# A change to a kernel

A Trainium2 kernel in raw Bass. Each change is traced through the code before it is run; then its result is given, and at the end why.

## The inputs

From the reference program:

~~~python
D_MODEL = 1024
BATCH = 1
SEQ = 512
DEPTH = 2
N_A_LAYERS = DEPTH // 2
N_B_LAYERS = DEPTH - N_A_LAYERS
CONV_WIDTH = 31
D_FF = 2816
FFN_CONV_WIDTH = 3
N_HEADS = 8
HEAD_DIM = 64
V_DIM = 2 * HEAD_DIM
Q_BLOCK = 128
EPS = 1e-6
NEG_INF = -1e30
kernel_name = "yoco_conformer_diffattn_convffn"
_drawn_inputs = setup_inputs
def setup_inputs(seed: int = 0) -> dict:
    key = jax.random.key(seed)
    ks = iter(jax.random.split(key, 40))
    def nrm(shape, scale):
        return jax.random.normal(next(ks), shape, jnp.float32) * scale
    def gain(shape):
        return 1.0 + 0.05 * jax.random.normal(next(ks), shape, jnp.float32)
    na, nbl, d = N_A_LAYERS, N_B_LAYERS, D_MODEL
    qk_width = N_HEADS * 2 * HEAD_DIM
    v_width = N_HEADS * V_DIM
    return {
        "x": nrm((BATCH, SEQ, d), 1.0),
        "conv_norm_g": gain((na, d)),
        "conv_pw1_w": nrm((na, d, 2 * d), d ** -0.5),
        "conv_pw1_b": nrm((na, 2 * d), 0.02),
        "conv_dw_w": nrm((na, CONV_WIDTH, d), CONV_WIDTH ** -0.5),
        "conv_dw_b": nrm((na, d), 0.02),
        "conv_ln_g": gain((na, d)),
        "conv_ln_b": nrm((na, d), 0.02),
        "conv_pw2_w": nrm((na, d, d), d ** -0.5),
        "conv_pw2_b": nrm((na, d), 0.02),
        "kv_norm_g": gain((d,)),
        "w_k": nrm((d, qk_width), d ** -0.5),
        "w_v": nrm((d, v_width), d ** -0.5),
        "k_norm_g": gain((HEAD_DIM,)),
        "attn_norm_g": gain((nbl, d)),
        "w_q": nrm((nbl, d, qk_width), d ** -0.5),
        "q_norm_g": gain((nbl, HEAD_DIM)),
        "lambda_q1": nrm((nbl, HEAD_DIM), 0.1),
        "lambda_k1": nrm((nbl, HEAD_DIM), 0.1),
        "lambda_q2": nrm((nbl, HEAD_DIM), 0.1),
        "lambda_k2": nrm((nbl, HEAD_DIM), 0.1),
        "subln_g": gain((nbl, V_DIM)),
        "w_o": nrm((nbl, v_width, d), v_width ** -0.5),
        "ffn_norm_g": gain((DEPTH, d)),
        "ffn_w_in": nrm((DEPTH, d, 2 * D_FF), d ** -0.5),
        "ffn_dw_w": nrm((DEPTH, FFN_CONV_WIDTH, 2 * D_FF), FFN_CONV_WIDTH ** -0.5),
        "ffn_dw_b": nrm((DEPTH, 2 * D_FF), 0.02),
        "ffn_w_out": nrm((DEPTH, D_FF, d), D_FF ** -0.5),
    }
def setup_inputs(seed=0):
    import zlib
    import numpy as np
    out = dict(_drawn_inputs(seed))
    spreads = {}
    factors = {'conv_ln_b': 2.674,
     'k_norm_g': 3.409,
     'attn_norm_g': 3.393,
     'q_norm_g': 2.799,
     'lambda_k1': 4.885,
     'lambda_q2': 5.458,
     'lambda_k2': 8.0,
     'ffn_dw_b': 2.812}
    for name, (base, spread) in spreads.items():
        noise = np.random.default_rng([zlib.crc32(name.encode()), seed]).standard_normal(out[name].shape)
        drawn = base * np.exp(spread * noise) if base else spread * noise
        out[name] = __import__('jax').numpy.asarray(drawn.astype(out[name].dtype))
    for name, factor in factors.items():
        out[name] = (out[name] * factor).astype(out[name].dtype)
    return out
~~~

## The kernel

This version passes the check below. Parts that the changes do not touch are left out, as marked.

~~~python
import math
from contextlib import ExitStack, contextmanager
import numpy as np
import concourse.bass as bass
from concourse import mybir
F32 = mybir.dt.float32
F32R = mybir.dt.float32r
BF16 = mybir.dt.bfloat16
ALU = mybir.AluOpType
ACT = mybir.ActivationFunctionType
AX_X = mybir.AxisListType.X
P = 128
D = 1024
SEQ = 512
KT = D // P
TB = SEQ // P
TAPS = 31
D_FF = 2816
FT = D_FF // P
FTAPS = 3
HEADS = 8
HD = 64
VD = 2 * HD
EPS = 1e-6
NEG = -1e30
LAM_INIT = 0.8 - 0.6 * math.exp(-0.3)
RING = 2
SLOT = KT * 2 * P
TILE0 = 2
GROUPS = HEADS // 2
CHUNKS = [KT, KT, FT - 2 * KT]
DVE_TILES = [0, 1, 2, 3]
PE_TILES = [4, 5, 6, 7]
PHASES = 2
FIRST_PARAMS = 3 * KT
WARM = 14
OFFSETS = (TAPS + 1) // PHASES
BAND = (TAPS + 2) * HD
HALF_SEQ = SEQ // PHASES
PHASE_COLS = HALF_SEQ + OFFSETS - 1
BANDS = PHASES * len(PE_TILES)
PARAM_WIDTHS = [
    ("conv_norm_g", KT), ("pw1_b", 2 * KT), ("dw_w", KT * TAPS), ("dw_b", KT), ("ln_g", KT), ("ln_b", KT),
    ("pw2_b", KT), ("kv_norm_g", KT), ("attn_norm_g", KT), ("ffn_norm_g", 2 * KT), ("ffn_dw_w", 2 * 2 * FT * FTAPS),
    ("ffn_dw_b", 2 * 2 * FT), ("k_norm_g", 1), ("q_norm_g", 1), ("subln_g", 1),
]
PARAM_AT = {}
N_PARAMS = 0
for _name, _width in PARAM_WIDTHS:
    PARAM_AT[_name] = N_PARAMS
    N_PARAMS += _width
def unit_plan():
    first, widths = {}, []
    def phase(name, count, width=SLOT):
        first[name] = len(widths)
        widths.extend([width] * count)
    def ffn(layer):
        for c, tiles in enumerate(CHUNKS):
            phase(("in", layer, c), tiles)
            phase(("out", layer, c), KT // 2, tiles * 2 * P)
# ... lines 61 to 68 left out
FIRST, WIDTHS, STARTS = unit_plan()
UNITS = len(WIDTHS)
SETS = [[3], [2, 0], [1]]
ORDER = [b for blocks in SETS for b in blocks]
PLACE = {b: ORDER.index(b) for b in ORDER}
SET_OF = {b: n for n, blocks in enumerate(SETS) for b in blocks}
COLUMN = {3: 0, 2: 0, 0: 3 * P, 1: 0}
TRI = {b: b * (b + 1) // 2 * P for b in ORDER}
def component(h, n, c):
    return 8 * h + 2 * PLACE[SETS[n][0]] + (c + 1) * len(SETS[n])
SLOTS = [["turn K"], [], ["turn C"], ["turn Q"], ["output"], ["score A"], ["norm output"], ["score B"],
         [], ["turn A", "turn output"], ["score C"], ["turn B"]]
LATE = ("turn C", "output", "norm output", "turn output")
LEAD = 20
WO_PAIRS = [2, 3, 0, 1]
PART = 5
HELD = 6
FILL = {q: [("part",) + divmod(n, PART) for n in (2 * q, 2 * q + 1)] for q in range(10)}
# ... lines 87 to 90 left out
PART_ADDED = {3: 0, 5: 1, 8: 2, 10: 3}
LETTER = {"A": 0, "B": 1, "C": 2}
# ... lines 93 to 105 left out
class Own:
    def __init__(self, engine, semaphore):
        self.engine, self.semaphore, self.base, self.count = engine, semaphore, 0, 0
    def mark(self, instruction):
        instruction.then_inc(self.semaphore, 1)
        self.count += 1
        return self.count
    def wait(self, count):
        self.engine.wait_ge(self.semaphore, self.base + count)
    @contextmanager
    def loop(self, times, each):
        before = self.base + self.count
        with self.engine.Fori(0, times) as i:
            self.base, self.count = before + each * i, 0
            yield i
            assert self.count == each, (self.count, each)
        self.base, self.count = before + each * times, 0
def trunk(nc, x_t, stream, params, lambdas, out_t):
    with ExitStack() as ctx:
        def sb(name, shape, dtype=F32):
            return ctx.enter_context(nc.sbuf_tensor(name, shape, dtype))
        def sem(name):
            return ctx.enter_context(nc.semaphore(name))
        HOME = 2048
        top = -(-nc.sbuf_base // HOME) * HOME
        def put(name, at, shape, dtype=F32):
            size = 2 if dtype == BF16 else 4
            end = at + -(-math.prod(shape[1:]) * size // 64) * 64
            return nc.alloc_sbuf_tensor_at(name, shape, dtype, offset=at)[(slice(None),) * len(shape)], end
        x, at = put("x", top, [P, KT, SEQ])
        xg_hi, at = put("xg_hi", at, [P, KT, SEQ], F32R)
        xg_lo, at = put("xg_lo", at, [P, KT, SEQ], F32R)
        w_raw, at = put("w_raw", at, [P, RING, SLOT])
        w_hi, at = put("w_hi", at, [P, RING, SLOT], F32R)
        w_lo, at = put("w_lo", at, [P, RING, SLOT], F32R)
        wo_hi = xg_hi.rearrange("p (j k) s -> p j (k s)", j=2)
        wo_lo = xg_lo.rearrange("p (j k) s -> p j (k s)", j=2)
        par, at = put("par", at, [P, N_PARAMS])
        ident, at = put("ident", at, [P, P])
        ones, at = put("ones", at, [P, P])
        ident16, at = put("ident16", at, [P, P], BF16)
        mask16, at = put("mask16", at, [P, P], BF16)
        small, at = put("small", at, [P, 128])
        conv_area = -(-at // HOME) * HOME
        at = conv_area
        act_hi, at = put("act_hi", at, [P, KT, SEQ], F32R)
# ... lines 152 to 172 left out
        sq, at = put("sq", area, [P, 2, SEQ])
        sq_sum, at = put("sq_sum", at, [P, SEQ])
        rs, at = put("rs", at, [P, SEQ])
        ms, own_area = put("ms", at, [P, SEQ])
        UP = SEQ + FTAPS - 1
        ffn_u, at = put("ffn_u", own_area, [P, 4, UP])
        ffn_t, at = put("ffn_t", at, [P, 4, SEQ])
        CP = SEQ + TAPS - 1
        conv_u, at = put("conv_u", conv_area, [P, KT, CP])
        u2, at = put("u2", at, [P, BANDS, PHASE_COLS])
        assert at <= area
        conv_a, at = put("conv_a", own_area, [P, 2, SEQ])
        conv_b, at = put("conv_b", at, [P, SEQ])
        conv_c, at = put("conv_c", at, [P, KT, SEQ])
        ln_sq, at = put("ln_sq", at, [P, 2, SEQ])
        band_sb, at = put("band_sb", at, [P, 2 * SLOT])
        zeros = band_sb[:, 2 * SLOT - BAND:2 * SLOT]
        neg_mean = conv_a[:, 0, :]
        lam_in, at = put("lam_in", at, [P, 4, HD])
        lam_prod, at = put("lam_prod", at, [P, 2, HD])
        v_hi, at = put("v_hi", area, [P, 2, TB, 2 * VD], F32R)
        v_lo, at = put("v_lo", at, [P, 2, TB, 2 * VD], F32R)
        k_sb, at = put("k_sb", at, [P, 2, TB, 2 * P])
        q_sb, at = put("q_sb", at, [P, 2, TB, 2 * P])
        kq_sq, at = put("kq_sq", at, [P, TB, 2 * P])
        kT_hi, at = put("kT_hi", at, [P, SEQ], F32R)
        kT_lo, at = put("kT_lo", at, [P, SEQ], F32R)
        qT_hi, at = put("qT_hi", at, [P, SEQ], F32R)
        qT_lo, at = put("qT_lo", at, [P, SEQ], F32R)
        dT_hi, at = put("dT_hi", at, [P, 10 * P], F32R)
        dT_lo, at = put("dT_lo", at, [P, 10 * P], F32R)
        prob, at = put("prob", at, [P, 2, 2, SEQ])
        o_sb, at = put("o_sb", at, [P, TB, VD])
        bank = [ctx.enter_context(nc.psum_tensor(f"bank{n}", [P, SEQ], F32)) for n in range(8)]
        CONV = (4, 5, 6)
        BIAS = 3
        VAR = 0
        band = nc.dram_tensor("band", (len(PE_TILES), P, BAND), F32, kind="Internal").ap()
        NORM = 7
        WO_LAST = (4, 5, 6, 2)
# ... lines 213 to 216 left out
        w_in = [sem(f"w_in{n}") for n in range(RING)]
# ... lines 218 to 222 left out
        w_lo_done = sem("w_lo_done")
        tiles = sem("tiles")
# ... lines 225 to 247 left out
        c_sig = sem("c_sig")
        c_u = sem("c_u")
        pad_done = sem("pad_done")
        c_tap = sem("c_tap")
        c_done = sem("c_done")
        zeros_set = sem("zeros_set")
        band_zero = [sem(f"band_zero{n}") for n in range(2)]
        band_set = sem("band_set")
        band_in = [sem(f"band_in{n}") for n in range(4)]
        band_used = sem("band_used")
        band_out = sem("band_out")
        u_split = sem("u_split")
        bias_summed = sem("bias_summed")
        bias_mm = sem("bias_mm")
        mean_mm = sem("mean_mm")
# ... lines 263 to 296 left out
        def p(name, n=0, width=1):
            at = PARAM_AT[name] + n
            return par[:, bass.ds(at, width)]
        gains = {"conv": ("conv_norm_g", 0), "ffn0": ("ffn_norm_g", 0), "kqv": None, "ffn1": ("ffn_norm_g", KT)}
        row_gain = {FIRST["kqv"] + 3 * g + u: ("kv_norm_g", "attn_norm_g", "kv_norm_g")[u]
                    for g in range(GROUPS) for u in range(3)}
        XG = {"conv": 0, "ffn0": KT, "kqv": 2 * KT, "ffn1": 3 * KT}
        SQ = XG
        def band_slot(n):
            return n if n < 2 else 2 + n % 2
        def band_home(n):
            return w_raw[:, n, 0:SLOT] if n < 2 else band_sb[:, (n % 2) * SLOT:(n % 2 + 1) * SLOT]
        def band_count(n):
            return 32 if n < 2 else 32 * (n // 2)
        block = ctx.enter_context(nc.Block())
        @block.sync
        def _(sp):
            sp.dma_start(par[:, 0:FIRST_PARAMS], params[:, 0:FIRST_PARAMS]).then_inc(par_in, 16)
            sp.dma_start(w_raw[:, 0, 0:SLOT // 2], stream[:, 0:SLOT // 2]).then_inc(w_first, 16)
            for k in range(KT):
                sp.dma_start(x[:, k, :], x_t[k * P:(k + 1) * P, :]).then_inc(x_in[k], 16)
                if k == 1:
                    sp.dma_start(w_raw[:, 0, SLOT // 2:SLOT], stream[:, SLOT // 2:SLOT]).then_inc(w_in[0], 16)
            sp.dma_start(w_raw[:, 1, :], stream[:, STARTS[1]:STARTS[2]]).then_inc(w_in[1], 16)
            sp.dma_start(par[:, FIRST_PARAMS:N_PARAMS], params[:, FIRST_PARAMS:N_PARAMS]).then_inc(par_rest, 16)
            sp.dma_start(lam_in, lambdas).then_inc(lam_in_sem, 16)
            def fill(tile):
                sp.dma_start(bass.AP(band.tensor, tile * P * BAND, [[BAND, P], [1, BAND]]), zeros).then_inc(band_zero[tile // 2], 16)
            def load_band(n):
                tile, h = divmod(n, 2)
                for r in range(PHASES):
                    sp.dma_start(band_home(n)[r * HD:(r + 1) * HD, :],
                                 bass.AP(band.tensor, (tile * P + h * HD) * BAND + r * HD, [[BAND, HD], [1, SLOT]])
                                 ).then_inc(band_in[band_slot(n)], 16)
            def scatter(pair):
                sp.wait_ge(band_zero[pair], 32)
                for i in (2 * pair, 2 * pair + 1):
                    for h in range(2):
                        sp.dma_start(bass.AP(band.tensor, (i * P + h * HD) * BAND + HD, [[BAND + 1, HD], [HD, TAPS]]),
                                     bass.AP(params.tensor, h * HD * N_PARAMS + PARAM_AT["dw_w"] + PE_TILES[i] * TAPS,
                                             [[N_PARAMS, HD], [1, TAPS]]),
                                     allow_slow_non_contiguous=True).then_inc(band_set, 16)
            sp.wait_ge(zeros_set, 1)
            for n in range(RING, KT, RING):
                for j in range(RING):
                    sp.wait_ge(w_lo_done, n + j - RING + 1)
                    sp.dma_start(w_raw[:, j, :], stream[:, STARTS[n + j]:STARTS[n + j + 1]]).then_inc(w_in[j], 16)
                if n == RING:
                    for tile in range(len(PE_TILES)):
                        fill(tile)
                else:
                    scatter((n - 2 * RING) // RING)
            sp.wait_ge(band_set, 32 * len(PE_TILES))
            for n in range(2):
                sp.wait_ge(w_lo_done, KT - RING + n + 1)
                load_band(n)
            load_band(2)
            load_band(3)
            for n in range(4, BANDS):
                if n in (4, 5):
                    sp.wait_ge(band_used, n - 3)
                    sp.dma_start(w_raw[:, n % 2, :], stream[:, STARTS[KT + n % 2]:STARTS[KT + n % 2 + 1]]).then_inc(w_in[n % 2], 16)
                sp.wait_ge(band_used, n - 1)
                load_band(n)
            n = KT + RING
            while n < UNITS:
                width = WIDTHS[n]
                count = 1
                while n + count < UNITS and WIDTHS[n + count] == width and n + count != FIRST["wo"]:
                    count += 1
                if n == FIRST["wo"]:
                    for u, pair in enumerate(WO_PAIRS):
                        sp.wait_ge(w_lo_done, n + u - RING + 1)
                        sp.dma_start(w_raw[:, u % RING, :], stream[:, STARTS[n + pair]:STARTS[n + pair + 1]]
                                     ).then_inc(w_in[u % RING], 16)
                    n += len(WO_PAIRS)
                    continue
                assert n % RING == 0 and count % RING == 0
                with sp.Fori(0, count // RING) as i:
                    for j in range(RING):
                        sp.wait_ge(w_lo_done, n + j - RING + 1 + RING * i)
                        sp.dma_start(w_raw[:, j, 0:width],
                                     stream[:, bass.ds(STARTS[n] + j * width + RING * width * i, width)]
                                     ).then_inc(w_in[j], 16)
                n += count
            for k in range(KT):
                sp.wait_ge(x_new, 3 * KT + k + 1)
                sp.dma_start(out_t[k * P:(k + 1) * P, :], x[:, k, :]).then_inc(out_s, 16)
            sp.wait_ge(out_s, 16 * KT)
        @block.gpsimd
        def _(pool):
            own = Own(pool, pool_own)
            own.mark(pool.memset(ident[:, :], 0.0))
            own.mark(pool.memset(ident16[:, :], 0.0))
            n = own.mark(pool.memset(mask16[:, :], 0.0))
            own.wait(n)
            pool.affine_select(out=ident[:, :], in_=ident[:, :], compare_op=ALU.not_equal, fill=1.0, base=0,
                               pattern=[[-1, P]], channel_multiplier=1).then_inc(const_ready, 1)
            pool.affine_select(out=ident16[:, :], in_=ident16[:, :], compare_op=ALU.not_equal, fill=1.0, base=0,
                               pattern=[[-1, P]], channel_multiplier=1).then_inc(const_ready, 1)
            pool.affine_select(out=mask16[:, :], in_=mask16[:, :], compare_op=ALU.is_ge, fill=NEG, base=0,
                               pattern=[[-1, P]], channel_multiplier=1).then_inc(const_ready, 1)
            pool.memset(half[:, :], -0.5).then_inc(const_ready, 1)
            pool.wait_ge(const_ready, 4)
            pool.memset(zeros, 0.0).then_inc(zeros_set, 1)
            def sum_squares(stage):
                at = SQ[stage]
                for k in range(KT):
                    pool.wait_ge(sq_done, at + k + 1)
                    if k == 0:
                        pool.tensor_copy(sq_sum, sq[:, k % 2, :]).then_inc(sq_added, 1)
                    else:
                        pool.wait_ge(sq_added, 2 + at + k)
                        pool.tensor_tensor(sq_sum, sq_sum, sq[:, k % 2, :], ALU.add).then_inc(sq_added, 1)
            def power(out, in_, shape):
                return pool.tensor_tensor(out, in_, half.broadcast_to(shape), ALU.pow)
            sum_squares("ffn0")
            sum_squares("kqv")
            def dense(g, q):
                if g == GROUPS or q % 2 == 0:
                    return
                q //= 2
                if q in (5, 8):
                    u = q // 8
                    pool.wait_ge(kq_summed, 2 * g + u + 1)
                    own.wait(own.mark(pool.tensor_scalar(kq_scale, stat, 1.0 / HD, EPS, ALU.mult, ALU.add)))
                    own.wait(own.mark(power(kq_scale, kq_scale, [P, 4 * TB])))
                    by_block = kq_scale.rearrange("p (b c) -> p b c", c=4)
                    pool.tensor_tensor(by_block, by_block, rs_t.rearrange("p (b c) -> p b c", c=1).broadcast_to([P, TB, 4]),
                                       ALU.mult).then_inc(kq_rooted, 1)
            def step(h, name):
                if name == "output":
                    pool.wait_ge(o_squared, h + 1)
                    own.wait(own.mark(pool.tensor_scalar(o_in, o_ms, 1.0 / VD, EPS, ALU.mult, ALU.add)))
                    own.wait(own.mark(power(o_in, o_in, [P, TB])))
                    pool.tensor_tensor(o_scale, o_in, inv[:, h % 2, :, 0], ALU.mult).then_inc(o_root, 1)
            attention_schedule(dense, step)
        @block.scalar
        def _(act):
            places = iter(range(92, 108))
            def fetch_table(function):
                at = next(places)
                act.activation(small[:, at:at + 1], eps, function)
            def split_weights(n, j):
                act.wait_ge(w_in[j], (n - j) * (16 // RING) + 16)
                act.wait_ge(tiles, TILE0 + 2 * n - 2)
                act.activation(w_hi[:, j, :], w_raw[:, j, :], ACT.Copy).then_inc(w_hi_done, 1)
            def split_gained(n, parts):
                j = n % RING
                if 0 in parts:
                    act.wait_ge(w_in[j], (n - j) * (16 // RING) + 16)
                    act.wait_ge(tiles, TILE0 + 2 * n - 2)
                for k in (2 * part + i for part in parts for i in range(2)):
                    cols = slice(k * 2 * P, (k + 1) * 2 * P)
                    got = act.activation(w_hi[:, j, cols], w_raw[:, j, cols], ACT.Copy, scale=p(row_gain[n], k))
                    if k % 2:
                        got.then_inc(w_hi_part, 1)
            def xg_tile(stage, k, square=True):
                scale = p(gains[stage][0], gains[stage][1] + k) if gains[stage] else 1.0
                act.activation(xg_hi[:, k, :], x[:, k, :], ACT.Copy, scale=scale).then_inc(xg_hi_done, 1)
                if square:
                    act.wait_ge(sq_added, SQ[stage] + k + 1)
                    act.activation(sq[:, k % 2, :], x[:, k, :], ACT.Square).then_inc(sq_done, 1)
            def mean_square(stage_n):
                if stage_n:
                    fetch_table(ACT.Sqrt)
                act.wait_ge(norm_mm, stage_n + 1)
                act.activation(ms, bank[NORM][:, :], ACT.Sqrt, bias=eps, scale=1.0 / D).then_inc(norm_ms, 1)
                fetch_table(ACT.Silu if stage_n else ACT.Sigmoid)
            act.wait_ge(dve_const, 1)
            fetch_table(ACT.Sqrt)
            act.wait_ge(w_first, 16)
            act.activation(w_hi[:, 0, 0:SLOT // 2], w_raw[:, 0, 0:SLOT // 2], ACT.Copy).then_inc(w_first_hi, 1)
            act.wait_ge(par_in, 16)
            def first_square(k):
                act.wait_ge(sq_added, SQ["conv"] + k + 1)
                act.activation(sq[:, k % 2, :], x[:, k, :], ACT.Square).then_inc(sq_done, 1)
            squares = {4: (0, 1), 5: (2,), 6: (3,)}
            for k in range(KT):
                act.wait_ge(x_in[k], 16)
                xg_tile("conv", k, square=False)
                if k == 1:
                    act.wait_ge(w_in[0], 16)
                    act.activation(w_hi[:, 0, SLOT // 2:SLOT], w_raw[:, 0, SLOT // 2:SLOT], ACT.Copy).then_inc(w_hi_done, 1)
                for n in squares.get(k, ()):
                    first_square(n)
# ... lines 483 to 488 left out
            for m in range(KT):
                act.wait_ge(c_g, m + 1)
                act.activation(conv_a[:, 1, :], conv_a[:, 1, :], ACT.Sigmoid, bias=p("pw1_b", KT + m)).then_inc(c_sig, 1)
                if 0 < m < KT - 2:
                    split_weights(m + 2, m % RING)
                act.wait_ge(c_u, m + 1)
                if m in PE_TILES:
                    act.wait_ge(pad_done, 1)
                    n = 2 * (m - PE_TILES[0])
                    for h in range(2):
                        for r in range(PHASES):
                            got = act.activation(u2[r * HD:(r + 1) * HD, n + h, :],
                                                 conv_u[h * HD:(h + 1) * HD, m, r:CP:PHASES], ACT.Copy)
                    got.then_inc(u_split, 1)
                else:
                    act.activation(conv_c[:, m, :], conv_u[:, m, 0:SEQ], ACT.Identity, bias=p("dw_b", m),
                                   scale=p("dw_w", m * TAPS)).then_inc(c_tap, 1)
            for n in range(BANDS):
                tile, h = divmod(n, 2)
                act.wait_ge(band_used, n + 1)
                for e in range(PHASES):
                    got = act.activation(conv_c[h * HD:(h + 1) * HD, PE_TILES[tile], e:SEQ:PHASES],
                                         bank[CONV[n % len(CONV)]][(1 - e) * HD:(2 - e) * HD, 0:HALF_SEQ], ACT.Copy)
                got.then_inc(band_out, 1)
                if n in (2, 3):
                    split_weights(KT + n % 2, n % 2)
            fetch_table(ACT.Sqrt)
            for k in range(KT):
                act.wait_ge(xc_done, k + 1)
                if k >= 2:
                    act.wait_ge(var_mm, k - 1)
                act.activation(ln_sq[:, k % 2, :], conv_c[:, k, :], ACT.Square).then_inc(xc_sq, 1)
            act.wait_ge(var_mm, KT)
            act.activation(ms, bank[VAR][:, :], ACT.Sqrt, bias=eps, scale=1.0 / D).then_inc(var_ms, 1)
            fetch_table(ACT.Silu)
            for k in range(KT):
# ... lines 525 to 527 left out
                act.wait_ge(y_s, k + 1)
                act.activation(act_hi[:, k, :], conv_c[:, k, :], ACT.Copy).then_inc(a_hi_done, 1)
            def residual_units(first, count, stage, ahead=1):
                for u in range(count):
# ... lines 532 to 544 left out
            def split_rest(j):
                n = FIRST["in", 1, 0] + j
                act.wait_ge(tiles, TILE0 + 2 * n - 2)
                act.activation(w_hi[:, j, PART * 2 * P:SLOT], w_raw[:, j, PART * 2 * P:SLOT], ACT.Copy).then_inc(w_hi_done, 1)
            def projection_end():
                for k in range(KT):
                    act.wait_ge(x_new, SQ["ffn1"] - KT + k + 1)
                    if k == 0:
                        act.wait_ge(tiles, TILE0 + 2 * FIRST["wo"] + 2)
                    xg_tile("ffn1", k)
                    if k == 2:
                        split_rest(0)
                split_rest(1)
# ... lines 558 to 639 left out
            def d_hi(h, n):
                act.wait_ge(dt_done, 3 * h + n + 1)
                for b in SETS[n]:
                    w = (b + 1) * P
                    got = act.activation(dT_hi[:, TRI[b]:TRI[b] + w], bank[6][:, COLUMN[b]:COLUMN[b] + w], ACT.Copy)
                got.then_inc(dT_h, 1)
            def exps(h, n):
                for c in range(2):
                    act.wait_ge(m_done, component(h, n, c))
                    for b in SETS[n]:
                        w = (b + 1) * P
                        act.activation(prob[:, n % 2, c, COLUMN[b]:COLUMN[b] + w], bank[4 + c][:, COLUMN[b]:COLUMN[b] + w],
                                       ACT.Exp, bias=neg_max[:, 2 * b + c:2 * b + c + 1],
                                       accum_out=prob_sum[:, 2 * b + c:2 * b + c + 1]).then_inc(e_done, 1)
            def step(h, name):
                if name == "turn K":
                    act.wait_ge(turned, 2 * h + 1)
                    act.activation(kT_hi[:, :], bank[7][:, :], ACT.Copy, scale=p("k_norm_g")).then_inc(turned_hi, 1)
                elif name == "turn Q":
                    act.wait_ge(turned, 2 * h + 2)
                    act.activation(qT_hi[:, :], bank[6][:, :], ACT.Copy, scale=gq8).then_inc(turned_hi, 1)
                elif name == "output":
                    act.wait_ge(o_done, h + 1)
# ... lines 663 to 666 left out
                elif name == "turn output":
                    act.wait_ge(oT_done, h + 1)
                    act.activation(act_hi[:, h, :], bank[7][:, :], ACT.Copy, scale=gsub).then_inc(oT_h, 1)
                elif name.startswith("score"):
                    exps(h, LETTER[name[-1]])
# ... lines 672 to 677 left out
        def _(dve):
            own = Own(dve, dve_own)
            sub = ALU.subtract
            def split_weights(n, j):
                dve.wait_ge(w_hi_done, n + 1)
                dve.tensor_tensor(w_lo[:, j, :], w_raw[:, j, :], w_hi[:, j, :].bitcast(F32), sub).then_inc(w_lo_done, 1)
            def split_gained(n, parts):
                j = n % RING
                for k in (2 * part + i for part in parts for i in range(2)):
                    cols = slice(k * 2 * P, (k + 1) * 2 * P)
                    dve.wait_ge(w_hi_part, 4 * (n - FIRST["kqv"]) + k // 2 + 1)
                    got = dve.scalar_tensor_tensor(out=w_lo[:, j, cols], in0=w_raw[:, j, cols], scalar=p(row_gain[n], k),
                                                   in1=w_hi[:, j, cols].bitcast(F32), op0=ALU.mult, op1=sub)
                if k == KT - 1:
                    got.then_inc(w_lo_done, 1)
            def xg_lo_tile(stage, k):
                scale = p(gains[stage][0], gains[stage][1] + k) if gains[stage] else 1.0
                dve.wait_ge(xg_hi_done, XG[stage] + k + 1)
                dve.scalar_tensor_tensor(out=xg_lo[:, k, :], in0=x[:, k, :], scalar=scale,
                                         in1=xg_hi[:, k, :].bitcast(F32), op0=ALU.mult, op1=sub).then_inc(xg_lo_done, 1)
            own.mark(dve.memset(ones[:, :], 1.0))
            dve.memset(conv_u[:, :, 0:TAPS - 1], 0.0).then_inc(pad_done, 1)
            n = own.mark(dve.memset(eps, EPS))
            own.wait(n)
            dve.sem_inc(banks_free, RING)
            dve.sem_inc(a_lo_done, 2)
            dve.sem_inc(sq_added, 2)
            dve.sem_inc(dve_const, 1)
            def first_weights(signal, cols):
                dve.wait_ge(signal, 1)
                return dve.tensor_tensor(w_lo[:, 0, cols], w_raw[:, 0, cols], w_hi[:, 0, cols].bitcast(F32), sub)
            first_weights(w_first_hi, slice(0, SLOT // 2)).then_inc(w_first_lo, 1)
            dve.wait_ge(par_in, 16)
            def add_square(stage, k):
                at = SQ[stage]
                dve.wait_ge(sq_done, at + k + 1)
                if k == 1:
                    dve.tensor_tensor(sq_sum, sq[:, 0, :], sq[:, 1, :], ALU.add).then_inc(sq_added, 2)
                else:
                    dve.wait_ge(sq_added, 2 + at + k)
                    dve.tensor_tensor(sq_sum, sq_sum, sq[:, k % 2, :], ALU.add).then_inc(sq_added, 1)
            for k in range(KT):
                dve.wait_ge(x_in[k], 16)
                xg_lo_tile("conv", k)
                if k == 1:
                    first_weights(w_hi_done, slice(SLOT // 2, SLOT)).then_inc(w_lo_done, 1)
                if 4 <= k < KT - 1:
                    add_square("conv", k - 3)
# ... lines 726 to 728 left out
            def inverse_root(n):
                dve.wait_ge(norm_ms, n)
                dve.reciprocal(rs, ms).then_inc(norm_rs, 1)
                dve.wait_ge(norm_rs, n)
# ... lines 733 to 847 left out
            def split_rest(j):
                dve.wait_ge(w_hi_done, FIRST["in", 1, 0] + j + 1)
                dve.tensor_tensor(w_lo[:, j, PART * 2 * P:SLOT], w_raw[:, j, PART * 2 * P:SLOT],
                                  w_hi[:, j, PART * 2 * P:SLOT].bitcast(F32), sub).then_inc(w_lo_done, 1)
# ... lines 852 to 975 left out
            def d_lo(h, n):
                dve.wait_ge(dT_h, 3 * h + n + 1)
                for b in SETS[n]:
                    w = (b + 1) * P
                    got = dve.tensor_tensor(dT_lo[:, TRI[b]:TRI[b] + w], bank[6][:, COLUMN[b]:COLUMN[b] + w],
                                            dT_hi[:, TRI[b]:TRI[b] + w].bitcast(F32), sub)
                got.then_inc(dT_l, 1)
            def maxima(h, n):
                for c in range(2):
                    dve.wait_ge(s_done, component(h, n, c))
                    for b in SETS[n]:
                        dve.tensor_reduce(neg_max[:, 2 * b + c:2 * b + c + 1],
                                          bank[4 + c][:, COLUMN[b]:COLUMN[b] + (b + 1) * P],
                                          AX_X, ALU.max, negate=True).then_inc(m_done, 1)
# ... lines 990 to 1043 left out
        def _(pe):
            def weights(w, j, k, m):
                return w[:, j, (k * 2 + m) * P:(k * 2 + m + 1) * P]
            def passes(out, j, m, k, hi, lo, first, last, whi=w_hi, wlo=w_lo):
                for s, (w, v) in enumerate(((whi, hi), (whi, lo), (wlo, hi))):
                    got = pe.matmul(out, weights(w, j, k, m), v[:, k, :], start=(k == first and s == 0),
                                    stop=(k == last and s == 2), skip_group_check=True)
                return got
            def begin(n):
                pe.wait_ge(w_lo_done, n + 1)
                pe.wait_ge(banks_free, n + 1)
            def unit(n, j, hi, lo, count, late=0, ready=None, between=None, at=None, begun=False, each=None):
# ... lines 1056 to 1065 left out
                for m, k in order:
# ... lines 1067 to 1069 left out
                    if k == count - 1:
                        got.then_inc(tiles, 1)
                    if between and (m, k) == (0, at):
                        between()
                    if each and m == 0:
                        each(k)
            def square_sum(stage_n):
                pe.wait_ge(sq_added, 2 + KT * (stage_n + 1))
                pe.matmul(bank[NORM][:, :], ones[:, :], sq_sum, start=True, stop=True).then_inc(norm_mm, 1)
            def square_add(k):
                pe.wait_ge(sq_done, SQ["ffn1"] + k + 1)
                pe.matmul(bank[NORM][:, :], ones[:, :], sq[:, k % 2, :], start=(k == 0), stop=(k == KT - 1),
                          skip_group_check=True).then_inc(norm_mm if k == KT - 1 else sq_added, 1)
            def xg_ready(stage):
                return lambda k: pe.wait_ge(xg_lo_done, XG[stage] + k + 1)
            pe.wait_ge(dve_const, 1)
            pe.wait_ge(const_ready, 4)
# ... lines 1087 to 1089 left out
            def first_ready(k):
                if k == KT // 2:
                    begin(0)
                xg_ready("conv")(k)
            unit(0, 0, xg_hi, xg_lo, KT, 4, first_ready, begun=True)
            unit(1, 1, xg_hi, xg_lo, KT, between=lambda: square_sum(0), at=1)
            with pe.Fori(1, KT // 2) as i:
                for j in range(2):
                    unit(2 * i + j, j, xg_hi, xg_lo, KT)
            def mean(m, start=False, stop=False):
                return pe.matmul(bank[NORM][:, :], ones[:, :], conv_c[:, m, :], start=start, stop=stop, skip_group_check=True)
            for n in range(BANDS):
                tile, h = divmod(n, 2)
                pe.wait_ge(u_split, tile + 1)
                pe.wait_ge(band_in[band_slot(n)], band_count(n))
                if n >= len(CONV):
                    pe.wait_ge(band_out, n - len(CONV) + 1)
                for o in range(OFFSETS):
                    got = pe.matmul(bank[CONV[n % len(CONV)]][:, 0:HALF_SEQ], band_home(n)[:, o * P:(o + 1) * P],
                                    u2[:, n, o:o + HALF_SEQ], start=o == 0, stop=o == OFFSETS - 1, skip_group_check=True)
                got.then_inc(band_used, 1)
                if n == 1:
                    pe.wait_ge(bias_summed, 1)
                    pe.wait_ge(banks_free, RING + KT)
                    pe.matmul(bank[BIAS][:, 0:1], ones[:, :], dw_b_sum, start=True, stop=True,
                              skip_group_check=True).then_inc(bias_mm, 1)
                if h == 1:
                    if tile < len(DVE_TILES) - 1:
                        pe.wait_ge(c_done, tile + 1)
                        mean(DVE_TILES[tile], start=tile == 0)
                    if tile:
                        pe.wait_ge(band_out, 2 * tile)
                        mean(PE_TILES[tile - 1])
            pe.wait_ge(c_done, len(DVE_TILES))
            mean(DVE_TILES[-1])
            pe.wait_ge(band_out, BANDS)
            mean(PE_TILES[-1], stop=True).then_inc(mean_mm, 1)
            for k in range(KT):
                pe.wait_ge(xc_sq, k + 1)
                pe.matmul(bank[VAR][:, :], ones[:, :], ln_sq[:, k % 2, :], start=k == 0, stop=k == KT - 1).then_inc(var_mm, 1)
            def residual_units(first, hi, lo, count, late, ready):
                unit(first, 0, hi, lo, count, late, ready)
                unit(first + 1, 1, hi, lo, count)
                unit(first + 2, 0, hi, lo, count)
                unit(first + 3, 1, hi, lo, count)
# ... lines 1135 to 1153 left out
            def dense(g, q):
                if g == GROUPS:
                    for kind, tile, k in FILL.get(q, []):
# ... lines 1157 to 1163 left out
                        elif kind == "held":
                            if k == 0:
                                pe.wait_ge(part_added, tile + 1)
                                pe.wait_ge(w_lo_done, FIRST["wo"] + RING + tile // 2 + 1)
                            passes(bank[tile][:, :], tile // 2, tile % 2, k, act_hi, act_lo, 0, KT - 1, wo_hi, wo_lo)
# ... lines 1169 to 1194 left out
            def turn(h, n):
                pe.wait_ge(d_done, 4 * h + PLACE[SETS[n][-1]] + 1)
                for b in SETS[n]:
                    for k in range(b + 1):
                        at = COLUMN[b] + k * P
                        got = pe.transpose(bank[6][:, at:at + P], prob[:, n % 2, 0, at:at + P], ident[:, :])
                got.then_inc(dt_done, 1)
# ... lines 1202 to 1204 left out
                def block(c, b):
                    return bank[4 + c][:, COLUMN[b]:COLUMN[b] + (b + 1) * P]
# ... lines 1207 to 1278 left out
def column_tiles(v):
    return v.reshape(-1, P).T
def unit_block(w, rows, columns):
    w = w[rows[0] * P:(rows[0] + rows[1]) * P]
    w = np.concatenate([w[:, c * P:(c + 1) * P] for c in columns], axis=1)
    return w.reshape(rows[1], P, 2 * P).transpose(1, 0, 2).reshape(P, rows[1] * 2 * P)
# ... lines 1285 to 1287 left out
    def ffn(layer):
        done = 0
        for tiles in CHUNKS:
            blocks.extend(unit_block(i["ffn_w_in"][layer], (0, KT), (done + t, FT + done + t)) for t in range(tiles))
            blocks.extend(unit_block(i["ffn_w_out"][layer], (done, tiles), c) for c in pairs)
            done += tiles
# ... lines 1294 to 1296 left out
    blocks.extend(unit_block(w, (0, KT), c) for c in pairs for w in (i["w_k"], i["w_q"][0], i["w_v"]))
# ... lines 1298 to 1300 left out
def kernel(**inputs):
# ... lines 1302 to 1305 left out
    params = np.concatenate([
        column_tiles(i["conv_norm_g"]), column_tiles(i["conv_pw1_b"]),
        i["conv_dw_w"][0].reshape(TAPS, KT, P).transpose(2, 1, 0).reshape(P, KT * TAPS),
        column_tiles(i["conv_dw_b"]), column_tiles(i["conv_ln_g"]), column_tiles(i["conv_ln_b"]),
        column_tiles(i["conv_pw2_b"]), column_tiles(i["kv_norm_g"]), column_tiles(i["attn_norm_g"]),
        column_tiles(i["ffn_norm_g"]),
# ... lines 1312 to 1322 left out
    args = [nc.dram_tensor(n, a.shape, F32, kind="ExternalInput").ap() for n, a in arrays.items()]
    out = nc.dram_tensor("out_t", (D, SEQ), F32, kind="ExternalOutput").ap()
    trunk(nc, *args, out)
    got = _run(nc, [arrays], core_ids=[0]).results[0]["out_t"]
    return np.ascontiguousarray(got.T).reshape(1, SEQ, D)
~~~

## The check

Each version is built for the chip and then run in the instruction-level simulator with its race detector on. The run must end, and the outputs must be finite and agree with the reference within bounds. A version can fail by a data race, a semaphore race, a deadlock, NaN or inf, wrong values, a read of memory that it has not written, or a refusal by the build. The simulator fills memory that was never written with NaN and refuses most reads of bytes that still belong to an earlier tile.

## Change 1, to the kernel above

~~~diff
--- before.py
+++ after.py
@@ -29,16 +29,23 @@
 TILE0 = 2
 GROUPS = HEADS // 2
 CHUNKS = [KT, KT, FT - 2 * KT]
-DVE_TILES = [0, 1, 2, 3]
-PE_TILES = [4, 5, 6, 7]
-PHASES = 2
+DVE_TILES = [0, 1, 2]
+PE_TILES = [3, 4, 5, 6, 7]
+PHASES = 4
+CH = P // PHASES
+OFFSETS = (TAPS + PHASES - 2) // PHASES + 1
+BAND_COLS = OFFSETS * P
+BAND = (OFFSETS * PHASES + PHASES - 1) * CH
+PHASE_SEQ = SEQ // PHASES
+PHASE_COLS = PHASE_SEQ + OFFSETS - 1
+BANDS = PHASES * len(PE_TILES)
 FIRST_PARAMS = 3 * KT
 WARM = 14
-OFFSETS = (TAPS + 1) // PHASES
-BAND = (TAPS + 2) * HD
-HALF_SEQ = SEQ // PHASES
-PHASE_COLS = HALF_SEQ + OFFSETS - 1
-BANDS = PHASES * len(PE_TILES)
+RAW_BANDS = 3
+SB_BANDS = 3
+XG_BANDS = 7
+BAND_LOADS = PHASES
+HOMES = RAW_BANDS + SB_BANDS + XG_BANDS
 PARAM_WIDTHS = [
     ("conv_norm_g", KT), ("pw1_b", 2 * KT), ("dw_w", KT * TAPS), ("dw_b", KT), ("ln_g", KT), ("ln_b", KT),
     ("pw2_b", KT), ("kv_norm_g", KT), ("attn_norm_g", KT), ("ffn_norm_g", 2 * KT), ("ffn_dw_w", 2 * 2 * FT * FTAPS),
@@ -133,6 +140,7 @@
             end = at + -(-math.prod(shape[1:]) * size // 64) * 64
             return nc.alloc_sbuf_tensor_at(name, shape, dtype, offset=at)[(slice(None),) * len(shape)], end
         x, at = put("x", top, [P, KT, SEQ])
+        xg_band, _ = put("xg_band", at, [P, XG_BANDS * BAND_COLS])
         xg_hi, at = put("xg_hi", at, [P, KT, SEQ], F32R)
         xg_lo, at = put("xg_lo", at, [P, KT, SEQ], F32R)
         w_raw, at = put("w_raw", at, [P, RING, SLOT])
@@ -185,8 +193,8 @@
         conv_b, at = put("conv_b", at, [P, SEQ])
         conv_c, at = put("conv_c", at, [P, KT, SEQ])
         ln_sq, at = put("ln_sq", at, [P, 2, SEQ])
-        band_sb, at = put("band_sb", at, [P, 2 * SLOT])
-        zeros = band_sb[:, 2 * SLOT - BAND:2 * SLOT]
+        band_sb, at = put("band_sb", at, [P, SB_BANDS * BAND_COLS])
+        zeros = band_sb[:, SB_BANDS * BAND_COLS - BAND:SB_BANDS * BAND_COLS]
         neg_mean = conv_a[:, 0, :]
         lam_in, at = put("lam_in", at, [P, 4, HD])
         lam_prod, at = put("lam_prod", at, [P, 2, HD])
@@ -251,9 +259,9 @@
         c_tap = sem("c_tap")
         c_done = sem("c_done")
         zeros_set = sem("zeros_set")
-        band_zero = [sem(f"band_zero{n}") for n in range(2)]
+        band_zero = [sem(f"band_zero{n}") for n in range(len(PE_TILES))]
         band_set = sem("band_set")
-        band_in = [sem(f"band_in{n}") for n in range(4)]
+        band_in = [sem(f"band_in{n}") for n in range(HOMES)]
         band_used = sem("band_used")
         band_out = sem("band_out")
         u_split = sem("u_split")
@@ -303,11 +311,18 @@
         XG = {"conv": 0, "ffn0": KT, "kqv": 2 * KT, "ffn1": 3 * KT}
         SQ = XG
         def band_slot(n):
-            return n if n < 2 else 2 + n % 2
+            return n if n < HOMES else n - HOMES + RAW_BANDS
         def band_home(n):
-            return w_raw[:, n, 0:SLOT] if n < 2 else band_sb[:, (n % 2) * SLOT:(n % 2 + 1) * SLOT]
+            at = band_slot(n)
+            if at < RAW_BANDS:
+                home = w_raw.rearrange("p j c -> p (j c)")
+            elif at < RAW_BANDS + SB_BANDS:
+                home, at = band_sb, at - RAW_BANDS
+            else:
+                home, at = xg_band, at - RAW_BANDS - SB_BANDS
+            return home[:, at * BAND_COLS:(at + 1) * BAND_COLS]
         def band_count(n):
-            return 32 if n < 2 else 32 * (n // 2)
+            return 16 * BAND_LOADS * (n // HOMES + 1)
         block = ctx.enter_context(nc.Block())
         @block.sync
         def _(sp):
@@ -321,21 +336,20 @@
             sp.dma_start(par[:, FIRST_PARAMS:N_PARAMS], params[:, FIRST_PARAMS:N_PARAMS]).then_inc(par_rest, 16)
             sp.dma_start(lam_in, lambdas).then_inc(lam_in_sem, 16)
             def fill(tile):
-                sp.dma_start(bass.AP(band.tensor, tile * P * BAND, [[BAND, P], [1, BAND]]), zeros).then_inc(band_zero[tile // 2], 16)
+                sp.dma_start(bass.AP(band.tensor, tile * P * BAND, [[BAND, P], [1, BAND]]), zeros).then_inc(band_zero[tile], 16)
             def load_band(n):
-                tile, h = divmod(n, 2)
                 for r in range(PHASES):
-                    sp.dma_start(band_home(n)[r * HD:(r + 1) * HD, :],
-                                 bass.AP(band.tensor, (tile * P + h * HD) * BAND + r * HD, [[BAND, HD], [1, SLOT]])
+                    sp.dma_start(band_home(n)[r * CH:(r + 1) * CH, :],
+                                 bass.AP(band.tensor, n * CH * BAND + r * CH, [[BAND, CH], [1, BAND_COLS]])
                                  ).then_inc(band_in[band_slot(n)], 16)
-            def scatter(pair):
-                sp.wait_ge(band_zero[pair], 32)
-                for i in (2 * pair, 2 * pair + 1):
-                    for h in range(2):
-                        sp.dma_start(bass.AP(band.tensor, (i * P + h * HD) * BAND + HD, [[BAND + 1, HD], [HD, TAPS]]),
-                                     bass.AP(params.tensor, h * HD * N_PARAMS + PARAM_AT["dw_w"] + PE_TILES[i] * TAPS,
-                                             [[N_PARAMS, HD], [1, TAPS]]),
-                                     allow_slow_non_contiguous=True).then_inc(band_set, 16)
+            def scatter(tile):
+                sp.wait_ge(band_zero[tile], 16)
+                for g in range(PHASES):
+                    sp.dma_start(bass.AP(band.tensor, (tile * PHASES + g) * CH * BAND + (PHASES - 1) * CH,
+                                         [[BAND + 1, CH], [CH, TAPS]]),
+                                 bass.AP(params.tensor, g * CH * N_PARAMS + PARAM_AT["dw_w"] + PE_TILES[tile] * TAPS,
+                                         [[N_PARAMS, CH], [1, TAPS]]),
+                                 allow_slow_non_contiguous=True).then_inc(band_set, 16)
             sp.wait_ge(zeros_set, 1)
             for n in range(RING, KT, RING):
                 for j in range(RING):
@@ -345,18 +359,23 @@
                     for tile in range(len(PE_TILES)):
                         fill(tile)
                 else:
-                    scatter((n - 2 * RING) // RING)
-            sp.wait_ge(band_set, 32 * len(PE_TILES))
-            for n in range(2):
-                sp.wait_ge(w_lo_done, KT - RING + n + 1)
+                    for tile in range(len(PE_TILES))[n - 2 * RING:n - RING]:
+                        scatter(tile)
+            scatter(len(PE_TILES) - 1)
+            sp.wait_ge(band_set, 16 * BANDS)
+            for n in range(RAW_BANDS):
+                sp.wait_ge(w_lo_done, KT - RING + 1 if n == 0 else KT)
                 load_band(n)
-            load_band(2)
-            load_band(3)
-            for n in range(4, BANDS):
-                if n in (4, 5):
-                    sp.wait_ge(band_used, n - 3)
-                    sp.dma_start(w_raw[:, n % 2, :], stream[:, STARTS[KT + n % 2]:STARTS[KT + n % 2 + 1]]).then_inc(w_in[n % 2], 16)
-                sp.wait_ge(band_used, n - 1)
+            for n in range(RAW_BANDS, RAW_BANDS + SB_BANDS):
+                load_band(n)
+            sp.wait_ge(tiles, TILE0 + 2 * KT)
+            for n in range(RAW_BANDS + SB_BANDS, HOMES):
+                load_band(n)
+            for j in range(RING):
+                sp.wait_ge(band_used, 2 + j)
+                sp.dma_start(w_raw[:, j, :], stream[:, STARTS[KT + j]:STARTS[KT + j + 1]]).then_inc(w_in[j], 16)
+            for n in range(HOMES, BANDS):
+                sp.wait_ge(band_used, band_slot(n) + 1)
                 load_band(n)
             n = KT + RING
             while n < UNITS:
@@ -493,24 +512,25 @@
                     split_weights(m + 2, m % RING)
                 act.wait_ge(c_u, m + 1)
                 if m in PE_TILES:
-                    act.wait_ge(pad_done, 1)
-                    n = 2 * (m - PE_TILES[0])
-                    for h in range(2):
+                    act.wait_ge(pad_done, 2)
+                    n = PHASES * (m - PE_TILES[0])
+                    for g in range(PHASES):
                         for r in range(PHASES):
-                            got = act.activation(u2[r * HD:(r + 1) * HD, n + h, :],
-                                                 conv_u[h * HD:(h + 1) * HD, m, r:CP:PHASES], ACT.Copy)
+                            at = conv_u[g * CH:(g + 1) * CH, m, r:CP:PHASES]
+                            got = act.activation(u2[r * CH:(r + 1) * CH, n + g, 0:at.shape[-1]], at, ACT.Copy)
                     got.then_inc(u_split, 1)
                 else:
                     act.activation(conv_c[:, m, :], conv_u[:, m, 0:SEQ], ACT.Identity, bias=p("dw_b", m),
                                    scale=p("dw_w", m * TAPS)).then_inc(c_tap, 1)
             for n in range(BANDS):
-                tile, h = divmod(n, 2)
+                tile, g = divmod(n, PHASES)
                 act.wait_ge(band_used, n + 1)
                 for e in range(PHASES):
-                    got = act.activation(conv_c[h * HD:(h + 1) * HD, PE_TILES[tile], e:SEQ:PHASES],
-                                         bank[CONV[n % len(CONV)]][(1 - e) * HD:(2 - e) * HD, 0:HALF_SEQ], ACT.Copy)
+                    got = act.activation(conv_c[g * CH:(g + 1) * CH, PE_TILES[tile], e:SEQ:PHASES],
+                                         bank[CONV[tile % len(CONV)]][(PHASES - 1 - e) * CH:(PHASES - e) * CH,
+                                                                      g * PHASE_SEQ:(g + 1) * PHASE_SEQ], ACT.Copy)
                 got.then_inc(band_out, 1)
-                if n in (2, 3):
+                if n in (8, 11):
                     split_weights(KT + n % 2, n % 2)
             fetch_table(ACT.Sqrt)
             for k in range(KT):
@@ -696,7 +716,8 @@
                 dve.scalar_tensor_tensor(out=xg_lo[:, k, :], in0=x[:, k, :], scalar=scale,
                                          in1=xg_hi[:, k, :].bitcast(F32), op0=ALU.mult, op1=sub).then_inc(xg_lo_done, 1)
             own.mark(dve.memset(ones[:, :], 1.0))
-            dve.memset(conv_u[:, :, 0:TAPS - 1], 0.0).then_inc(pad_done, 1)
+            own.mark(dve.memset(u2[:, :, PHASE_COLS - 1:PHASE_COLS], 0.0))
+            dve.memset(conv_u[:, :, 0:TAPS - 1], 0.0).then_inc(pad_done, 2)
             n = own.mark(dve.memset(eps, EPS))
             own.wait(n)
             dve.sem_inc(banks_free, RING)
@@ -1099,29 +1120,28 @@
             def mean(m, start=False, stop=False):
                 return pe.matmul(bank[NORM][:, :], ones[:, :], conv_c[:, m, :], start=start, stop=stop, skip_group_check=True)
             for n in range(BANDS):
-                tile, h = divmod(n, 2)
+                tile, g = divmod(n, PHASES)
                 pe.wait_ge(u_split, tile + 1)
                 pe.wait_ge(band_in[band_slot(n)], band_count(n))
-                if n >= len(CONV):
-                    pe.wait_ge(band_out, n - len(CONV) + 1)
+                if tile >= len(CONV):
+                    pe.wait_ge(band_out, PHASES * (tile - len(CONV)) + g + 1)
                 for o in range(OFFSETS):
-                    got = pe.matmul(bank[CONV[n % len(CONV)]][:, 0:HALF_SEQ], band_home(n)[:, o * P:(o + 1) * P],
-                                    u2[:, n, o:o + HALF_SEQ], start=o == 0, stop=o == OFFSETS - 1, skip_group_check=True)
+                    got = pe.matmul(bank[CONV[tile % len(CONV)]][:, g * PHASE_SEQ:(g + 1) * PHASE_SEQ],
+                                    band_home(n)[:, o * P:(o + 1) * P], u2[:, n, o:o + PHASE_SEQ],
+                                    start=o == 0, stop=o == OFFSETS - 1, skip_group_check=True)
                 got.then_inc(band_used, 1)
-                if n == 1:
+                if n == 5:
                     pe.wait_ge(bias_summed, 1)
                     pe.wait_ge(banks_free, RING + KT)
                     pe.matmul(bank[BIAS][:, 0:1], ones[:, :], dw_b_sum, start=True, stop=True,
                               skip_group_check=True).then_inc(bias_mm, 1)
-                if h == 1:
-                    if tile < len(DVE_TILES) - 1:
-                        pe.wait_ge(c_done, tile + 1)
-                        mean(DVE_TILES[tile], start=tile == 0)
+                if g == PHASES - 1:
+                    for k in {0: (0,), 1: (1,), 3: (2,)}.get(tile, ()):
+                        pe.wait_ge(c_done, k + 1)
+                        mean(k, start=k == 0)
                     if tile:
-                        pe.wait_ge(band_out, 2 * tile)
+                        pe.wait_ge(band_out, PHASES * tile)
                         mean(PE_TILES[tile - 1])
-            pe.wait_ge(c_done, len(DVE_TILES))
-            mean(DVE_TILES[-1])
             pe.wait_ge(band_out, BANDS)
             mean(PE_TILES[-1], stop=True).then_inc(mean_mm, 1)
             for k in range(KT):
~~~

### Trace

1. The hunks, in order.
- Constants: `PHASES`=4, `CH`=32, `OFFSETS`=33//4+1=9, `BAND_COLS`=1152, `BAND`=39·32=1248, `PHASE_SEQ`=128, `PHASE_COLS`=136, `BANDS`=20, `HOMES`=13.
- `xg_band` is a new name over the bytes of `xg_hi` and `xg_lo`.
- `band_sb` becomes 3456 columns; `zeros` is its last 1248.
- `band_zero` has 5 semaphores, `band_in` 13.
- `band_slot`, `band_home` and `band_count` map 20 bands onto 13 homes.
- `load_band` and `scatter` work on 32-channel groups, and `fill` increments `band_zero[tile]`; the SP order and its waits on `w_lo_done`, `tiles` and `band_used` change.
- ACT: the `u2` split, `pad_done` 2, evacuation from `bank[CONV[tile % 3]]` at columns `g * PHASE_SEQ`, weight splits at n = 8, 11.
- DVE: a memset of the last `u2` column; `pad_done` rises by 2.
- PE: bank by tile, columns by group, a new `band_out` wait, bias at n = 5, means reordered.

2. Space. Is `u2` too large for `assert at <= area`? It was 8·271·4 = 8672 bytes and is now 20·136·4 = 10880. `conv_u` adds 8·542·4 = 17344, giving 28224 from `conv_area`. `area` is defined in lines left out, so the total cannot be formed. `xg_band` needs 7·1152·4 = 32256 bytes against 32768 in `xg_hi` and `xg_lo`. The three raw homes need 3456 of the 4096 columns of `w_raw`. `band_sb` shrinks from 4096 columns.

3. Band contents. Does the index arithmetic still give the convolution? `scatter` puts tap t of channel c at column 96 + c + 32t; the largest is 96+31+960 = 1087, below 1248. `load_band` reads columns 32r to 32r+1151, ending at 1247 for r = 3. Matmul o, output row 32q + c', therefore sees tap t = r + 4o + q − 3. `u2` phase r, column o + s, holds position 4(o+s) + r. With q = 3 − e, t = r + 4o − e, and the output position 4s + e plus t equals 4(s+o) + r. The evacuation takes rows `(PHASES - 1 - e) * CH`, which matches. The largest tap needed, r + 4o = 33, has o = 8.

4. The `u2` tail. `r:CP:PHASES` with CP = 542 yields 136 columns for r = 0, 1 and 135 for r = 2, 3. Column 135 of those rows comes from the new DVE memset. ACT overwrites that column for r = 0, 1 after `act.wait_ge(pad_done, 2)`, and that increment sits on the next DVE instruction, the `conv_u` memset, in the same in-order queue. Whether the builder accepts an increment of 2 on a memset: the passing line `then_inc(sq_added, 2)` on a DVE instruction is the same form, and `pad_done` has this single increment. Partition starts are 0, 32, 64, 96 with 32 partitions each.

5. DRAM order. For n = 4, `range(5)[0:2]` scatters tiles 0, 1; for n = 6, `[2:4]` scatters 2, 3; tile 4 follows. Each waits for its own `band_zero[tile]` at 16. `band_set` totals 20·16 = 320, the value awaited. The fills read `zeros`, columns 2208 to 3455 of `band_sb`, and bands 4 and 5 overwrite them only after all five `band_zero` waits.

6. Homes and counts. Band 0 lies in ring slot 0 and waits `w_lo_done` ≥ 7; bands 1 (columns 1152–2303) and 2 wait for 8. The refill of slot 0 waits `band_used` ≥ 2, covering bands 0 and 1; slot 1 waits for 3. Bands 13 to 19 reuse homes 3 to 9 after `band_used` ≥ 4 to 10, and `band_count` is 64, then 128, the full count each time.

7. `xg_band` and `tiles`. Can `sp.wait_ge(tiles, TILE0 + 2 * KT)` = 18 be met? Eight units give 16 increments. `split_weights(n)` waits for 2n, which for unit n must mean that unit n − 2 is done, or 2n − 2 tile increments, so two further increments exist; they stand in lines left out. Then 18 means all eight units have finished reading `xg_hi` and `xg_lo`, before band 6 lands there. The later rewrite of `xg_hi` is in left-out code. The splits at n = 8 (slot 0) and n = 11 (slot 1) wait on refills that depend on `band_used` ≤ 3, so no cycle forms.

8. PSUM, first trips. In the passing code band n used `CONV[n % 3]`: banks 4, 5, 6, 4, and PE waited for `band_out` ≥ n − 2 before reusing a bank. No bank was written while ACT read it. Now bands 0 to 3 all have tile = 0 and share bank 4, at columns 0, 128, 256, 384.
- Band 0: nine matmuls into `bank[4][:, 0:128]`, the last increments `band_used` to 1.
- ACT: `act.wait_ge(band_used, 1)`, then four copies read bank 4, partitions 96, 64, 32, 0 onward, columns 0–127.
- PE, band 1: waits `u_split` ≥ 1 and `band_in[1]` ≥ 64. `if tile >= len(CONV)` is false, so there is no `band_out` wait. It writes `bank[4][:, 128:256]` on all 128 partitions.
Does anything put band 1's matmuls after ACT's reads of band 0, or before them? ACT waits only for `band_used` ≥ 1, and PE waits on nothing that ACT's evacuation raises. The pair is unordered.

9. PSUM, middle and last trips. Band 9 (tile 2, g = 1) writes bank 6 while ACT may read band 8 there; again no wait. Band 13 (tile 3, g = 1) waits `band_out` ≥ 2, which covers only band 1, not band 12 in the same bank 4. Band 19 waits for 8, covering band 7, not band 18 in bank 5. The Trainium skill, "PSUM — Partial Sum Buffer", states that a TensorE write and a ScalarE read on one bank and quadrant collide even at disjoint columns, and that guards go by bank, not by address. The columns differ here, but the matmul covers all four quadrants. This is a bank conflict.

10. Written-bits. `start=o == 0` for group g clears the bits of the whole bank, but earlier groups have finished accumulating, since the matmuls run in program order, and the data stays. The values survive.

11. Means. `mean(k)` takes k = 0, 1, 2 at tiles 0, 1, 3 after `c_done` ≥ k + 1, with `start` on the first; the removed last `c_done` wait is now the one at tile 3. `band_out` ≥ 4·tile covers the previous tile. The DVE side of `c_done`, `bias_summed` and its use of `DVE_TILES` is left out.

12. Weighing. The indices, DMA counts and home reuse close on printed lines. The space assertion in step 2 stays open and would be met at build time, but it is only possible. The unordered PE write and ACT read on bank 4, bands 1 and 0, exists on every schedule and repeats in each tile. The remaining doubt is whether the detector compares banks or bytes; the check names bank conflicts. The forecast is a data race at the first band evacuation.

Verdict before the run: it fails with a data race (chance of passing: 17 in 100).

### Result

The version failed with a data race.

~~~text
PsumBankConflict: PSUM bank conflict (core 0): Activation READ(bank4) and the earlier PE WRITE(bank4) both use PSUM bank 4, partitions 96-127, and nothing orders them: the earlier instruction is PE instruction #425 and engine Activation is only synchronized with PE instructions through #408.
Prior Instruction I-5298 :  PE Matmult out=[dt.float32@bank4_set+256:[[512, 128], [1, 128]]] in=[dt.float32@u2_71_set+279:[[2720, 128], [1, 128]], dt.float32@w_raw_53_set+3200:[[4096, 128], [1, 128]]] start_tensor_calc=False stop_tensor_calc=False tile_size=(128, 128) tile_position=(0, 0) 
Current Instruction I-747 : ACT Activation wait:S[band_used]>=1 out=[dt.float32@conv_c_74_set+1536:[[4096, 32], [4, 128]]] in=[dt.float32@bank4_set+49152:[[512, 32], [1, 128]], 0, 1, 0] func=ActivationFunctionType.Copy 
~~~

## Trying a fix

Steps 8 and 9 found it: the message's ACT read of `bank4`, partitions 96-127, after `band_used` >= 1 is unordered against PE #425 writing `bank4_set+256`. A repair must order whole banks; rotating banks by band and waiting for `band_out` three bands back restores that.

~~~diff
--- before.py
+++ after.py
@@ -528,6 +528,6 @@
                 for e in range(PHASES):
                     got = act.activation(conv_c[g * CH:(g + 1) * CH, PE_TILES[tile], e:SEQ:PHASES],
-                                         bank[CONV[tile % len(CONV)]][(PHASES - 1 - e) * CH:(PHASES - e) * CH,
-                                                                      g * PHASE_SEQ:(g + 1) * PHASE_SEQ], ACT.Copy)
+                                         bank[CONV[n % len(CONV)]][(PHASES - 1 - e) * CH:(PHASES - e) * CH,
+                                                                   0:PHASE_SEQ], ACT.Copy)
                 got.then_inc(band_out, 1)
                 if n in (8, 11):
@@ -1124,8 +1124,8 @@
                 pe.wait_ge(u_split, tile + 1)
                 pe.wait_ge(band_in[band_slot(n)], band_count(n))
-                if tile >= len(CONV):
-                    pe.wait_ge(band_out, PHASES * (tile - len(CONV)) + g + 1)
+                if n >= len(CONV):
+                    pe.wait_ge(band_out, n - len(CONV) + 1)
                 for o in range(OFFSETS):
-                    got = pe.matmul(bank[CONV[tile % len(CONV)]][:, g * PHASE_SEQ:(g + 1) * PHASE_SEQ],
+                    got = pe.matmul(bank[CONV[n % len(CONV)]][:, 0:PHASE_SEQ],
                                     band_home(n)[:, o * P:(o + 1) * P], u2[:, n, o:o + PHASE_SEQ],
                                     start=o == 0, stop=o == OFFSETS - 1, skip_group_check=True)
~~~

Band n now writes bank 4, 5 or 6 only after band n - 3 was copied out, and its own copy waits for `band_used` >= n + 1, so each reuse is ordered both ways. No cycle appears: ACT's splits at bands 8 and 11 need refills that wait for `band_used` 2 and 3. The reused homes, the means and the later rewrites of `xg_hi` were not reached by the first run; a fault in the left-out DVE lines remains possible. Chance of passing: 86 in 100.

The patched version passed the check.

The run confirms that the patched version passes; it was not run on a chip. The patch cures the fault: three banks still rotate, now by band. It gives up the packing of a tile's four bands into one bank. Copying only after a tile's last band, with PE waiting for those copies before it reuses the bank, would be another repair (not run). `bank4_set+256` is band 2; step 8 traces band 1.

## Why change 1 failed

Accesses by two engines to one PSUM bank and quadrant must be ordered even at disjoint columns: the Trainium skill, "PSUM — Partial Sum Buffer", says that accesses which meet in time collide and raise an error, and that a colliding reader mostly gets wrong data. The original kernel rotated `CONV` by band and waited for `band_out` three bands back. A run on a chip would be harmed whenever the accesses overlap in time (not run).

The trace in hindsight. Steps 8 and 9 decided it, and their finding holds. Step 8 follows bands 1 and 0, which are also unordered; the message reports band 2 against band 0.

Step 9 has one false detail: "covers only band 1". `band_out` ≥ 2 covers bands 0 and 1, and the wait after band 11, `PHASES * tile` = 8, already covers up to band 7. Band 12 stays uncovered, so the finding holds. Step 12 is false where it says that the check names bank conflicts: the printed check names a data race and a semaphore race, and only the message of the run names a PSUM bank conflict.

The failing run settles two doubts: `assert at <= area` held, since the kernel built, and the detector reports disjoint columns of one bank. The patched version passed with the index arithmetic, DMA counts, reused homes and reordered means of the change in place. So the two `tiles` increments that step 7 inferred from left-out lines do not leave the wait for 18 unmet, and the unseen code that step 11 left open brought no failure.

To carry over. When a change packs several matmul outputs into column ranges of one PSUM bank, check that the accesses to that bank and quadrant by any two of TensorE, ScalarE and VectorE, reads and writes alike, are ordered, not just those to the same columns.
